# A change to a kernel

A Trainium2 kernel in Tile. Each change is traced through the code before it is run; then its result is given, and at the end why.

## The inputs

From the reference program:

~~~python
D_MODEL = 1024
BATCH = 1
SEQ = 256
DEPTH = 2
EPS = 1e-6
HEAD_DIM = 64
A_Q_HEADS = 8
A_KV_HEADS = 2
A_GROUP = A_Q_HEADS // A_KV_HEADS
WINDOW = 128
N_BUCKETS = 32
MAX_DISTANCE = 128
B_HEADS = 8
B_DK = 64
B_DV = 64
B_CONV = 4
CHUNK = 64
A_Q_W = A_Q_HEADS * HEAD_DIM
A_KV_W = A_KV_HEADS * HEAD_DIM
B_QK_W = B_HEADS * B_DK
B_V_W = B_HEADS * B_DV
B_QKV_W = 2 * B_QK_W + B_V_W
AB_SIZES = (A_Q_W, A_KV_W, A_KV_W, B_QKV_W, B_V_W, B_HEADS, B_HEADS)
AB_IN = sum(AB_SIZES)
AB_OUT = A_Q_W + B_V_W
LRU_WIDTH = D_MODEL
LRU_BLOCKS = 8
LRU_BW = LRU_WIDTH // LRU_BLOCKS
LRU_CONV = 4
LRU_C = 8.0
SC_WIDTH = D_MODEL // 2
SC_CONV = 3
CD_SIZES = (LRU_WIDTH, LRU_WIDTH, SC_WIDTH, SC_WIDTH, SC_WIDTH)
CD_IN = sum(CD_SIZES)
CD_OUT = LRU_WIDTH + SC_WIDTH
D_FF = 2816
N_EXPERTS = 8
TOP_K = 2
D_FF_EXPERT = 3584
N_EVEN = (DEPTH + 1) // 2
N_ODD = DEPTH // 2
kernel_name = 'hybrid_swa_deltanet_rglru_shortconv_moe'
~~~

The reference program's inputs, by name, type and shape:

~~~text
x: float32 [1, 256, 1024]
c: float32 [1, 1024]
rel_bias: float32 [32, 8]
ada_w: float32 [2, 1024, 6144]
ada_b: float32 [2, 6144]
norm_mix_w: float32 [2, 1024]
norm_ffn_w: float32 [2, 1024]
final_norm_w: float32 [1024]
ab_w_in: float32 [1, 1024, 2832]
attn_sinks: float32 [1, 8]
dn_conv_w: float32 [1, 4, 1536]
dn_a_log: float32 [1, 8]
dn_dt_bias: float32 [1, 8]
dn_norm_w: float32 [1, 64]
ab_w_out: float32 [1, 1024, 1024]
ffn_w_gate: float32 [1, 1024, 2816]
ffn_w_up: float32 [1, 1024, 2816]
ffn_w_down: float32 [1, 2816, 1024]
cd_w_in: float32 [1, 1024, 3584]
lru_conv_w: float32 [1, 4, 1024]
lru_conv_b: float32 [1, 1024]
lru_gate_a_w: float32 [1, 8, 128, 128]
lru_gate_a_b: float32 [1, 1024]
lru_gate_x_w: float32 [1, 8, 128, 128]
lru_gate_x_b: float32 [1, 1024]
lru_lambda: float32 [1, 1024]
sconv_w: float32 [1, 3, 512]
cd_w_out: float32 [1, 1536, 1024]
moe_router_w: float32 [1, 1024, 8]
moe_router_b: float32 [1, 8]
moe_w_gate: float32 [1, 8, 1024, 3584]
moe_w_up: float32 [1, 8, 1024, 3584]
moe_w_down: float32 [1, 8, 3584, 1024]
~~~

## The kernel

This version passes the check below. Parts that the changes do not touch are left out, as marked.

~~~python
import itertools
from contextlib import ExitStack
import numpy as np
import concourse.bass as bass
import concourse.tile as tile
from concourse import mybir
F32 = mybir.dt.float32
F32R = mybir.dt.float32r
BF16 = mybir.dt.bfloat16
I32 = mybir.dt.int32
AF = mybir.ActivationFunctionType
ALU = mybir.AluOpType
AX = mybir.AxisListType
PSUM = bass.MemoryType.PSUM
P = 128
T = 256
D = 1024
# ... lines 18 to 21 left out
NCH = FFE // 512
# ... lines 23 to 31 left out
COLS = dict(c=8, ada=96, nm=16, nf=16, dnc=48, lcw=32, lcb=8, gab=8, gxb=8, lam=8, scw=12)
# ... lines 33 to 37 left out
CONSTS = dict(ident=128, stri=128, slot=128, rev8=8, ones=128,
# ... lines 39 to 45 left out
def shape_constants():
# ... lines 47 to 53 left out
    put('ident', p == f)
# ... lines 55 to 74 left out
def layout(i):
    f = {k: np.asarray(v) for k, v in i.items()}
    A = {}
    A['x'] = f['x'].reshape(2, P, D).transpose(1, 0, 2)
# ... lines 79 to 81 left out
    parts = dict(ada=cols(f['ada_b']), c=cols(f['c']), nm=cols(f['norm_mix_w']), nf=cols(f['norm_ffn_w']),
# ... lines 83 to 85 left out
    A['colp'] = np.concatenate([parts[k] for k in COLS], axis=1)
    A['konst'] = shape_constants()
    A['rowp'] = np.concatenate([f['attn_sinks'].reshape(1, 8), f['dn_a_log'].reshape(1, 8),
                                f['dn_dt_bias'].reshape(1, 8), f['moe_router_b'].reshape(1, 8),
                                f['dn_norm_w'].reshape(1, 64)], axis=1)
    A['fnw'] = f['final_norm_w'].reshape(1, D)
    def blocks(w, n):
# ... lines 93 to 98 stand in the diff
    gt, bb, ab = w[:, 2304:2816], w[:, 2816:2824], w[:, 2824:2832]
    qa = qa.reshape(D, 2, 4, 64).transpose(0, 2, 1, 3).reshape(D, 512)
    gt = gt.reshape(D, 4, 2, 64).transpose(0, 2, 1, 3).reshape(D, 512)
    A['abs'] = blocks(np.concatenate([bb, ab] * 8, axis=1), 128)[0]
    A['abw'] = blocks(np.concatenate([ka, va, dk, dq, dv, qa], axis=1), 256)
    A['abg'] = blocks(gt, 256)
    wo = f['ab_w_out'][0]
    wa = wo[:512].reshape(2, 4, 64, D).transpose(1, 0, 2, 3).reshape(512, D)
    wd = wo[512:].reshape(4, 2, 64, D).transpose(1, 0, 2, 3).reshape(512, D)
    A['abo'] = np.concatenate([wa, wd], axis=0).reshape(4, 2, P, D).transpose(0, 2, 1, 3)
    dist = np.arange(P)[:, None] + P - np.arange(T)[None, :]
    idx = np.where((dist >= 0) & (dist < P), t5_bucket(dist), 32)
    tab = np.concatenate([f['rel_bias'], np.full((1, 8), -1e30, np.float32)], axis=0)
    A['bias'] = tab[idx].transpose(0, 2, 1)
    g = f['ffn_w_gate'][0].reshape(8, P, 11, 256)
    u = f['ffn_w_up'][0].reshape(8, P, 11, 256)
    A['fgu'] = np.stack([g, u], axis=0).transpose(3, 0, 2, 1, 4)
    A['fdn'] = f['ffn_w_down'][0].reshape(11, 2, P, D).transpose(0, 2, 1, 3)
    A['cdw'] = blocks(f['cd_w_in'][0], 256)
    A['cdo'] = f['cd_w_out'][0].reshape(6, 2, P, D).transpose(0, 2, 1, 3)
# ... lines 119 to 122 left out
        A[n] = f[s][0].reshape(NE, 2, 4, P, NCH, 512).transpose(0, 4, 1, 3, 2, 5)
    A['md'] = f['moe_w_down'][0].reshape(NE, NCH, 2, 2, P, D).transpose(0, 1, 2, 4, 3, 5)
    return {k: np.ascontiguousarray(v) for k, v in A.items()}
class K:
    def __init__(self, tc, A, out, dbg=None):
        self.tc, self.nc, self.A, self.out, self.dbg = tc, tc.nc, A, out, dbg or {}
# ... lines 129 to 131 left out
    def col(self, name, i, n=1):
        o = COFF[name][0] + i
        return self.colp[:, o:o + n]
    def kc(self, name):
        a, b = KOFF[name]
        return self.konst[:, a:b] if b <= NKEEP else self.konst0[:, a - NKEEP:b - NKEEP]
    def late(self):
        nc, A = self.nc, self.A
        nc.sync.dma_start(self.konst0, A['konst'][:, NKEEP:])
        nc.sync.dma_start(self.rowp, A['rowp'].to_broadcast([P, 96]))
        nc.sync.dma_start(self.konst[:, P:], A['konst'][:, P:NKEEP])
    def raw_tile(self):
        self.nraw = (self.nraw + 1) % (self.n1 + self.n3 + self.n2)
        pool = self.rawp if self.nraw < self.n1 else self.rawp3 if self.nraw < self.n1 + self.n3 else self.rawp2
        return pool.tile([P, 2048], F32, name="raw")
# ... lines 147 to 153 stand in the diff
            z = slice(a * b // n * i, a * b // n * (i + 1))
            self.nc.sync.dma_start(t[:, z], src.rearrange("p a b -> p (a b)")[:, z])
        return t[:, :a * b].rearrange("p (a b) -> p a b", a=a)
    def split(self, src):
        a, b = src.shape[1:]
        self.nhl = (self.nhl + 1) % (self.m1 + self.m2)
        pool = self.hlp if self.nhl < self.m1 else self.hlp2
        hi = pool.tile([P, 1024], F32R, name="hi")
        lo = pool.tile([P, 1024], F32R, name="lo")
        hv = hi[:, :a * b].rearrange("p (a b) -> p a b", a=a)
        lv = lo[:, :a * b].rearrange("p (a b) -> p a b", a=a)
        self.nc.scalar.copy(hv, src)
        n = 2 if self.fine else 1
        h = a // n if a > 1 else b // n
        for i in range(n):
            z = (slice(None), slice(i * h, i * h + h)) if a > 1 else (slice(None), slice(None), slice(i * h, i * h + h))
            self.nc.vector.tensor_tensor(lv[z], src[z], hv[z].bitcast(F32), op=ALU.subtract)
        return hv, lv
    def halves(self, src, by):
        r = self.raw(src)
        n = src.shape[1 if by == 'k' else 2] // 2
        for s in range(2):
            hs = slice(s * n, s * n + n)
            yield s, self.split(r[:, hs] if by == 'k' else r[:, :, hs])
    def mm3(self, ps, lhs, rhs, first, last):
        (lh, ll), (rh, rl) = lhs, rhs
        mm = self.nc.tensor.matmul
        mm(ps, lh, rh, start=first, stop=False)
        mm(ps, lh, rl, start=False, stop=False)
        mm(ps, ll, rh, start=False, stop=last)
    def ada_col(self, l, j, dst, plus1):
        nc = self.nc
        for u in range(4):
            raw = self.raw(self.A['adaw'][l * 24 + j * 4 + u])
            for h in range(2):
                q = 2 * u + h
                junk = self.ap.tile([P, D], BF16, name="ajunk", bufs=1)
                nc.vector.scalar_tensor_tensor(junk, raw[:, h], 1.0, self.crow, op0=ALU.mult, op1=ALU.mult,
                                               accum_out=dst[:, q:q + 1])
# ... lines 193 to 213 stand in the diff
        self.ada_col(l, j, v, plus1)
        self.row(dst, v)
    def row(self, dst, v):
        nc = self.nc
        for h in range(2):
            ps = self.psm.tile([P, 4, P], F32, name="ms")
            for q in range(4):
                nc.tensor.transpose(ps[:, q], v[:, h * 4 + q:h * 4 + q + 1].to_broadcast([P, P]), self.kc('ident'))
            nc.scalar.copy(dst[:, h * 512:h * 512 + 512], ps.rearrange("p q c -> p (q c)"))
    def table(self, f, after):
        self.nc.scalar.activation(self.dum, after, f, bias=self.one, scale=0.0)
    def rstd(self, pool, junk=None):
        nc = self.nc
        ss = pool.tile([P, 4], F32, name="ss")
        for t in range(2):
            for h in range(2):
                hs = slice(h * 512, h * 512 + 512)
                j = pool.tile([P, 512], F32, name="junk", tag="cv", bufs=2) if junk is None else junk
                nc.scalar.activation(j, self.x[:, t, hs], AF.Square, accum_out=ss[:, 2 * t + h:2 * t + h + 1])
        r = pool.tile([P, 2], F32, name="rstd")
        nc.vector.tensor_tensor(r, ss[:, 0:4:2], ss[:, 1:4:2], op=ALU.add)
# ... lines 235 to 262 stand in the diff
            nc.vector.tensor_tensor(lo[:, k], fk, hi[:, k].bitcast(F32), op=ALU.subtract)
        return hi, lo
    def proj_chan(self, units, xT, sink):
        for u, src in enumerate(units):
            ps = self.psp.tile([P, 2, T], F32, name="pj", bufs=3)
            for s, (hv, lv) in self.halves(src, 'c'):
                for k in range(8):
                    self.mm3(ps[:, s], (hv[:, k], lv[:, k]), (xT[0][:, k], xT[1][:, k]), k == 0, k == 7)
                if s == 1:
                    sink(u, ps)
                yield
    def residual(self, ps, t, h, grow, pool):
        nc = self.nc
        hs = slice(h * 512, h * 512 + 512)
        if pool is self.xtp:
            tmp = pool.tile([P, 512], F32, name="rtmp", tag=("xhi", "xlo")[h])
        else:
            tmp = pool.tile([P, 512], F32, name="rtmp", tag="Ub", bufs=2)
        nc.vector.tensor_tensor(tmp, ps, grow[:, hs], op=ALU.mult)
        nc.vector.tensor_tensor(self.x[:, t, hs], self.x[:, t, hs], tmp, op=ALU.add)
    def softplus_small(self, pool, y, shape, tag):
# ... lines 284 to 286 left out
        nc.scalar.activation(e, a, AF.Exp, scale=-1.0)
# ... lines 288 to 290 left out
        nc.vector.tensor_tensor(e, z, z, op=ALU.mult)
        nc.vector.tensor_scalar(q, e, 1.0 / 19.0, None, op0=ALU.mult)
        for m in range(17, 1, -2):
            nc.vector.scalar_tensor_tensor(q, q, 1.0 / m, e, op0=ALU.add, op1=ALU.mult)
        nc.vector.scalar_tensor_tensor(q, q, 1.0, z, op0=ALU.add, op1=ALU.mult)
# ... lines 296 to 302 stand in the diff
        M4 = [P, 2, 8, 64]
        H3 = [P, 8, 64]
        def cb():
            return self.psp.tile([P, 8, 64], F32, name="cb", bufs=4)
        def flat(ap):
            return ap.rearrange("p g c -> p (g c)")
        def conv_in(b, w0, tag, nrm):
            cv = wk.tile([P, 4, T], F32, name="cv", tag=tag, bufs=2 if tag == "cv" else 1)
            ss = []
# ... lines 312 to 324 stand in the diff
                nc.scalar.activation(cv[:, us], cv[:, us], AF.Silu)
                if nrm is not None:
                    sq = wk.tile([P, 2, T], F32, name="sq", tag="sq", bufs=2)
                    nc.scalar.activation(sq, cv[:, us], AF.Square)
                    if u == 0:
                        ss.append(cb())
                    sf = flat(ss[0])
                    for t in range(2):
                        for s in range(2):
                            o = t * 8 + (2 * u + s) * 2
                            nc.tensor.matmul(sf[:, o:o + 2], sq[:, s, t * P:(t + 1) * P], bones[:, 0:P:64],
                                             start=True, stop=True)
# ... lines 337 to 343 stand in the diff
        def small():
            hv, lv = self.split(self.raw(A['abs']))
            ps = self.psp.tile([P, 512], F32, name="pj", bufs=3)
            for k in range(8):
                self.mm3(ps[:, 0:T], (hv[:, k], lv[:, k]), (xT[0][:, k], xT[1][:, k]), k == 0, k == 7)
            abT = wk.tile([16, T], F32, name="abT", tag="Y", bufs=2)
            nc.scalar.copy(abT, ps[0:16, 0:T])
            pt = cb()
            for t in range(2):
                nc.tensor.transpose(flat(pt)[:, t * 16:t * 16 + 16], abT[:, t * P:(t + 1) * P], ident[0:16, 0:16])
            nc.vector.tensor_copy(ab.rearrange("p t h -> p (t h)"), flat(pt)[:, 0:32])
        def kv_sink(u, ps):
            nc.scalar.copy(kaT, ps[:, 0])
            vT = wk.tile([P, T], F32, name="vT", tag="pm0")
            nc.scalar.copy(vT, ps[:, 1])
            pt = cb()
            for t in range(2):
                nc.tensor.transpose(flat(pt)[:, t * P:(t + 1) * P], vT[:, t * P:(t + 1) * P], ident)
# ... lines 362 to 371 stand in the diff
        def qa_sink(u, ps):
            nc.scalar.copy(qaT[:, 2 * u:2 * u + 2], ps)
        gw = wk.tile([P, 2, 8, 64], F32, name="gw")
        def gate_proj():
            for u in range(2):
                ps = self.psp.tile([P, 2, 256], F32, name="pj", bufs=3)
                hs = slice(u * 4, u * 4 + 4)
                ws = list(self.halves(A['abg'][u], 'k'))
                for t in range(2):
                    ts_ = slice(t * P, (t + 1) * P)
                    for k in range(8):
                        hv, lv = ws[k // 4][1]
                        self.mm3(ps[:, t], (xT[0][:, k, ts_], xT[1][:, k, ts_]), (hv[:, k % 4], lv[:, k % 4]), k == 0, k == 7)
                    if t:
                        nc.scalar.activation(gw[:, :, hs], ps.rearrange("p t (h d) -> p t h d", d=64), AF.Silu)
                        nc.vector.tensor_tensor(gw[:, :, hs], gw[:, :, hs],
                                                self.rowp[:, None, None, 32:96].to_broadcast([P, 2, 4, 64]), op=ALU.mult)
                    yield
        oT = []
        def attention():
            rsum, mx8, neg, es = (wk.tile([P, 2, 8], F32, name=n) for n in ("rsum", "mx8", "neg", "es"))
            sinks = self.rowp[:, 0:8]
            bias = []
            for kv in range(2):
                for i2 in range(2):
                    bias.append(wk.tile([P, 2, T], F32, name=f"bias{kv}", tag=("sq", "cpad")[kv], bufs=2))
                    nc.scalar.dma_start(bias[-1], A['bias'][:, kv * 4 + i2 * 2:kv * 4 + i2 * 2 + 2])
            oT.append(self.xtp.tile([P, 8, T], F32R, name="ohi", tag="xhi"))
            oT.append(self.xtp.tile([P, 8, T], F32R, name="olo", tag="xlo"))
            rounds = [(kv, t) for kv in range(2) for t in range(2)]
            pms = {}
            def scores(kv, t):
# ... lines 404 to 408 left out
                for i2 in range(0, 4, 2):
                    lg = self.psp.tile([P, 2, nk], F32, name="pj", bufs=3)
                    for i in range(2):
                        nc.tensor.matmul(lg[:, i], qaT[e, i2 + i, t * P:(t + 1) * P], kaT[e, 0:nk], start=True, stop=True)
                    nc.vector.scalar_tensor_tensor(pm[:, i2:i2 + 2], lg, 0.125, bias[kv * 2 + i2 // 2][:, :, k0:],
                                                   op0=ALU.mult, op1=ALU.add)
                nc.vector.tensor_reduce(mx8[:, t, hs], pm, axis=AX.X, op=ALU.max)
                nc.vector.tensor_tensor(mx8[:, t, hs], mx8[:, t, hs], sinks[:, hs], op=ALU.max)
                nc.vector.tensor_scalar(neg[:, t, hs], mx8[:, t, hs], -1.0, None, op0=ALU.mult)
                nc.vector.tensor_tensor(es[:, t, hs], sinks[:, hs], mx8[:, t, hs], op=ALU.subtract)
                for i in range(4):
                    h = kv * 4 + i
                    nc.scalar.activation(pm[:, i], pm[:, i], AF.Exp, bias=neg[:, t, h:h + 1],
                                         accum_out=rsum[:, t, h:h + 1])
# ... lines 423 to 427 left out
                for i in range(4):
                    h = kv * 4 + i
                    nc.scalar.activation(pm[:, i], pm[:, i], AF.Copy, scale=rsum[:, t, h:h + 1])
            def values(kv, t):
                e = slice(kv * 64, kv * 64 + 64)
                pm = pms.pop((kv, t))
                pT = wk.tile([P, 2, 4, P], F32, name="pT", bufs=1)
                for s in range(t + 1):
                    pp = self.psp.tile([P, 4, P], F32, name="pj", bufs=3)
                    for i in range(4):
                        nc.tensor.transpose(pp[:, i], pm[:, i, s * P:(s + 1) * P], ident)
                    nc.scalar.copy(pT[:, s], pp)
                po = self.psp.tile([P, 4, P], F32, name="pj", bufs=3)
# ... lines 441 to 444 left out
                nc.scalar.copy(oT[0][e, 0:4, ts_], po[e])
                nc.vector.tensor_tensor(oT[1][e, 0:4, ts_], po[e], oT[0][e, 0:4, ts_].bitcast(F32), op=ALU.subtract)
            for i in range(5):
                if i < 4:
                    scores(*rounds[i])
                    yield
                if i:
                    values(*rounds[i - 1])
                    yield
        parts = dict(q=gq, v=gv, k=self.proj_chan([A['abw'][0]], xT, kv_sink),
                     a=self.proj_chan([A['abw'][7 + v] for v in range(2)], xT, qa_sink), g=gate_proj(), t=attention())
        def steps():
            for n in ORDER + "qvkagt":
                yield next(parts[n], None)
# ... lines 459 to 474 left out
        pg = self.psp.tile([P, 512], F32, name="cb", bufs=4)
# ... lines 476 to 514 left out
        nc.vector.tensor_tensor(brk, bf, rk, op=ALU.mult)
# ... lines 516 to 532 left out
        for hh, ps in enumerate(pair(kn, kn)):
# ... lines 534 to 576 left out
        for b, mname in ((8, 'mb8'), (16, 'mb16')):
            Ys = []
            for h in range(2):
                Ub = wk.tile(H3, F32, name="Ub", tag="Ub", bufs=2)
# ... lines 581 to 623 left out
        def turn(src, dsts):
            for t in range(2):
                kt = cb()
                for hp in range(4):
                    nc.tensor.transpose(kt.rearrange("p (q e) d -> p q (e d)", e=2)[:, hp],
                                        src[:, hp, t * P:(t + 1) * P], ident)
                for dst, v in dsts:
                    nc.vector.tensor_tensor(dst[:, t].rearrange("p q (e d) -> p (q e) d", e=2), kt,
                                            v[:, t * 8:t * 8 + 8, None].to_broadcast(H3), op=ALU.mult)
        kbe = wk.tile([P, 2, 4, P], F32, name="kbe")
        kdec = wk.tile([P, 2, 4, P], F32, name="kdec")
# ... lines 635 to 641 left out
        for hh, ps in enumerate(pair(kn, qn)):
# ... lines 643 to 740 left out
            ps = self.psp.tile([P, 4, P], F32, name="cb", bufs=4)
# ... lines 742 to 749 left out
        accs = [self.psp.tile([P, 512], F32, name="pj", bufs=3) for _ in range(3)]
        accs.append(self.psm.tile([P, 512], F32, name="ms"))
# ... lines 752 to 760 left out
    def out_proj(self, name, nblk, oT, grow, wk, accs, after=None):
# ... lines 762 to 781 left out
    def ffn(self, xT, g2, wk, fill):
        nc, A, tc = self.nc, self.A, self.tc
        with tc.tile_pool(name="psd", bufs=1, space=PSUM, reuse_waits="tile") as psd, \
# ... lines 785 to 795 left out
            for c in range(11):
                gu = [self.raw(A['fgu'][c, g]) for g in range(2)]
                rd = self.raw(A['fdn'][c])
                for s in range(2):
                    ps = psg.tile([P, 2, T], F32, name="gu")
                    cs = slice(s * P, (s + 1) * P)
                    for gi in range(2):
                        hv, lv = self.split(gu[gi][:, :, cs])
                        for k in range(8):
                            self.mm3(ps[:, gi], (hv[:, k], lv[:, k]), (xT[0][:, k], xT[1][:, k]), k == 0, k == 7)
                    hs_ = wk.tile([P, T], F32, name="hs", bufs=2)
# ... lines 807 to 823 left out
    def mixer_cd(self, xT, oT, wk):
        nc, A = self.nc, self.A
# ... lines 826 to 835 left out
            t = wk.tile([P, 2, n + T], F32, name=name, tag="pad", bufs=2)
# ... lines 837 to 839 left out
        def xc_sink(u, ps):
# ... lines 841 to 844 left out
            pad = padded("xpad", 3)
            nc.scalar.copy(pad[:, :, 3:], ps)
            q0 = 2 * u
            for s in range(2):
                q = q0 + s
                nc.scalar.activation(xc[:, q], ps[:, s], AF.Identity, bias=self.col('lcb', q),
                                     scale=self.col('lcw', 24 + q))
# ... lines 852 to 854 left out
            pr = self.psp.tile([P, 2, T], F32, name="cb", bufs=4)
            pi = self.psp.tile([P, 2, T], F32, name="cb", bufs=4)
# ... lines 857 to 864 left out
            us = slice(q0, q0 + 2)
            nc.vector.tensor_tensor(ii[:, us], ii[:, us], xc[:, us], op=ALU.mult)
        run(0, 4, xc_sink)
        def lru():
# ... lines 869 to 872 left out
            for u in range(4):
                us = slice(2 * u, 2 * u + 2)
# ... lines 875 to 902 left out
        def hd_sink(u, ps):
            pad = padded("spad", 2)
# ... lines 905 to 920 left out
        for _ in between:
# ... lines 922 to 931 left out
        ps = self.psm.tile([P, 512], F32, name="ms")
# ... lines 933 to 936 left out
    def logits(self, wk, pool):
        nc = self.nc
        hT = wk.tile([P, 2, 8, P], F32, name="hT", tag="lt")
        pl = self.psm.tile([P, 512], F32, name="ms")
        ss = wk.tile([P, 4], F32, name="ss")
        todo = [(t, h) for t in range(2) for h in range(2)]
        turned = []
        def turn():
            t, h = todo.pop(0)
            xt = self.x[:, t, h * 512:h * 512 + 512]
            ps = self.psp.tile([P, 4, P], F32, name="pj", bufs=3)
            for kk in range(4):
                nc.tensor.transpose(ps[:, kk], xt[:, kk * P:(kk + 1) * P], self.kc('ident'))
            (nc.scalar.copy if todo else nc.vector.tensor_copy)(hT[:, t, 4 * h:4 * h + 4], ps)
            j = wk.tile([P, 512], F32, name="junk", tag="cv", bufs=2)
            nc.scalar.activation(j, xt, AF.Square, accum_out=ss[:, 2 * t + h:2 * t + h + 1])
            turned.append((t, h))
        def times():
            t, h = turned.pop(0)
            for k in range(4 * h, 4 * h + 4):
                self.logit_last = nc.tensor.matmul(pl[:, t * 8:t * 8 + 8], hT[:, t, k], self.arw[:, k],
                                                   start=k == 0, stop=k == 7).ins
# ... lines 959 to 969 left out
        nc.scalar.activation(r, r, AF.Sqrt, bias=self.eps, scale=1.0 / D)
# ... lines 971 to 979 left out
                self.nc.tensor.matmul(ps, self.kc('ident'), self.x[:, 0, 0:512], start=True, stop=True)
    def route(self, wk, psg):
        nc, kc = self.nc, self.kc
# ... lines 983 to 1013 left out
        ps = self.psp.tile([P, 512], F32, name="ms")
# ... lines 1015 to 1028 left out
        nc.vector.tensor_reduce(nge, ge, axis=AX.X, op=ALU.add)
# ... lines 1030 to 1034 left out
        nc.vector.tensor_reduce(ie, pe, axis=AX.X, op=ALU.add)
# ... lines 1036 to 1104 left out
        ps = self.psp.tile([P, 512], F32, name="ms")
# ... lines 1106 to 1109 left out
                    nc.tensor.transpose(o[:, t * P:(t + 1) * P], po(t), self.kc('ident'))
                else:
                    nc.tensor.matmul(o[:, t * P:(t + 1) * P], po(t), self.kc('ident'), start=True, stop=True)
# ... lines 1113 to 1137 left out
    def gather_full(self, wk, X, a, xf):
        nc = self.nc
        c = (NE - NF) * HALF + a * P
        if xf is None:
            for e in (a, a + 1):
                X[e] = [wk.tile([P, 8, P], F32R, name=n, bufs=2) for n in ("xeh", "xel")]
        for k in range(8):
            ps = self.psp.tile([P, 2, P], F32, name="ms")
# ... lines 1146 to 1156 left out
    def expert_split(self, wk, X, e, xf):
        X[e] = [wk.tile([P, 8, P], F32R, name=n, bufs=2) for n in ("xeh", "xel")]
# ... lines 1159 to 1166 left out
        ps = self.slots(lambda t: self.po_of(e, t), e, CAP[e])
# ... lines 1168 to 1174 left out
    def moe(self, wk, psg, psd):
        nc, A = self.nc, self.A
        fs = [(e, c) for e in range(NF) for c in range(NCH)]
        hs = [(e, c) for e in range(NF, NE) for c in range(NCH)]
# ... lines 1179 to 1184 left out
        ident = self.kc('ident')
        X = {}
        units, parts, pend = [], {}, []
# ... lines 1188 to 1201 left out
        def load(u):
            while len(pend) <= u:
                name, i, a = units[len(pend)]
                e, c = chunks[i]
                src = A[name][bass.ds(self.expert[e], 1), c, a].rearrange("e p k f -> p (e k) f")
# ... lines 1207 to 1217 left out
        def proj(name, i):
            e = chunks[i][0]
            for a in range(2):
                for s, j in enumerate(unit(name, i, a)):
                    def step(j=j, a=a, s=s):
# ... lines 1223 to 1232 left out
                        hv, lv = parts.pop(j)
# ... lines 1234 to 1238 left out
        def down(i):
            e, c = chunks[i]
            for a in range(2):
                for s, j in enumerate(unit('md', i, a)):
                    def step(j=j, a=a, s=s):
                        k = a * 2 + s
                        first, last = c == 0 and k == 0, c == NCH - 1 and k == 3
# ... lines 1246 to 1257 left out
                        hv, lv = parts.pop(j)
# ... lines 1259 to 1271 left out
        def turn(i):
            h = st[i]
            ps = self.psp.tile([P, 4, P], F32, name="ms")
            for q in range(2 if half(i) else 4):
                nc.tensor.transpose(ps[:, q], h[:, q * P:(q + 1) * P], ident)
            yield
            if half(i):
                st[i] = wk.tile([P, 2, P], F32, name="hq", bufs=1)
                nc.scalar.copy(st[i], ps[:, 0:2])
                return
            hh = wk.tile([P, 4, P], F32R, name="hh", bufs=1)
            nc.scalar.copy(hh, ps)
            yield
            hl = wk.tile([P, 4, P], F32R, name="hl", bufs=1)
            nc.vector.tensor_tensor(hl, ps, hh.bitcast(F32), op=ALU.subtract)
            st[i] = (hh, hl)
        def scatter(e):
            pT, gs = X[e][-2:]
            def scale(a, g2):
# ... lines 1291 to 1305 left out
                        ps = self.psp.tile([P, 512], F32, name="ms")
# ... lines 1307 to 1327 left out
                    ps = self.psp.tile([P, 512], F32, name="ms")
# ... lines 1329 to 1405 left out
    def final_norm(self, wk, add=None):
        nc = self.nc
        ss = wk.tile([P, 4], F32, name="ss")
        r = wk.tile([P, 2], F32, name="rstd")
        junk = wk.tile([P, 512], F32, name="junk", tag="sg")
        for t in range(2):
            rt = r[:, t:t + 1]
            for h in range(2):
                if add:
                    add(t, h)
                nc.scalar.activation(junk, self.x[:, t, h * 512:h * 512 + 512], AF.Square, accum_out=ss[:, 2 * t + h:2 * t + h + 1])
            nc.vector.tensor_tensor(rt, ss[:, 2 * t:2 * t + 1], ss[:, 2 * t + 1:2 * t + 2], op=ALU.add)
            nc.scalar.activation(rt, rt, AF.Sqrt, bias=self.eps, scale=1.0 / D)
            nc.vector.reciprocal(rt, rt)
            o = wk.tile([P, D], F32, name="ofin", tag="xeh", bufs=2)
# ... lines 1421 to 1424 left out
    def overflow(self, wk, psg):
        nc, A, tc = self.nc, self.A, self.tc
        ident = self.kc('ident')
        top = nc.values_load(self.cnti[0:1, 8:9], min_val=0, max_val=T + P)
        with tc.If(top > P):
            hn = self.hn = [self.raw_tile().bitcast(F32R).rearrange("p (t d) -> p t d", t=2) for _ in range(2)]
            x3 = self.raw_tile().rearrange("p (t d) -> p t d", t=2)
            nc.sync.dma_start(x3, self.x3)
            for t in range(2):
                nc.scalar.activation(hn[0][:, t], x3[:, t], AF.Copy, scale=self.r2[:, t:t + 1])
                nc.vector.scalar_tensor_tensor(hn[1][:, t], x3[:, t], self.r2[:, t:t + 1], hn[0][:, t].bitcast(F32),
                                               op0=ALU.mult, op1=ALU.subtract)
            for e in range(NE):
                cnt = nc.values_load(self.cnti[0:1, e:e + 1], min_val=0, max_val=T)
                with tc.If(cnt > CAP[e]):
# ... lines 1440 to 1442 left out
                    for t in range(2):
                        nc.vector.tensor_tensor(pv[:, t], self.kc('slot'), pos[:, t:t + 1].to_broadcast([P, P]), op=ALU.is_equal)
                    ps = self.slots(lambda t: pv[:, t].bitcast(F32), e, P)
                    pT = wk.tile([P, T], F32, name="opT", tag="yl", bufs=1)
                    nc.scalar.copy(pT, ps[:, 0:T])
# ... lines 1448 to 1450 left out
                    for k4 in range(2):
                        ps = self.psp.tile([P, 4, P], F32, name="ms")
# ... lines 1453 to 1455 left out
                    ya = wk.tile([P, D], F32, name="oya", tag="xel", bufs=2)
                    nc.vector.memset(ya, 0.0)
                    with tc.For_i(0, NCH, 1) as c:
                        hg = []
                        for name in ('mg', 'mu'):
                            p = psg.tile([P, 512], F32, name="gu")
                            for a in range(2):
                                w = self.raw(A[name][bass.ds(self.expert[e], 1), bass.ds(c, 1), a].rearrange("e c p k f -> p (e c k) f"), self.rawp2)
                                for k in range(4):
                                    nc.tensor.matmul(p, xe[:, a * 4 + k], w[:, k], start=a + k == 0, stop=a * 4 + k == 7)
                            hg.append(p)
# ... lines 1467 to 1470 left out
                        p = self.psp.tile([P, 4, P], F32, name="ms")
                        for q in range(4):
                            nc.tensor.transpose(p[:, q], h[:, q * P:(q + 1) * P], ident)
# ... lines 1474 to 1476 left out
                        for a in range(2):
                            w = self.raw(A['md'][bass.ds(self.expert[e], 1), bass.ds(c, 1), a].rearrange("e c p k f -> p (e c k) f"), self.rawp2)
# ... lines 1479 to 1485 left out
                    for i in range(2):
                        hs = slice(i * 512, i * 512 + 512)
                        nc.vector.scalar_tensor_tensor(ya[:, hs], ya[:, hs], gs, self.g2[:, hs], op0=ALU.mult, op1=ALU.mult)
                        for t in range(2):
                            p = self.psp.tile([P, 512], F32, name="ms")
                            nc.tensor.matmul(p, pT[:, t * P:(t + 1) * P], ya[:, hs], start=True, stop=True)
                            nc.vector.tensor_tensor(self.x[:, t, hs], self.x[:, t, hs], p, op=ALU.add)
            self.final_norm(wk)
    def go(self, stop=None):
        tc, nc, A = self.tc, self.nc, self.A
        es = ExitStack()
        with es:
            cp = es.enter_context(tc.tile_pool(name="cp", bufs=1))
            self.nraw, self.n1, self.n2, self.n3 = -1, 5, 0, 0
            self.count = 0
            self.nhl, self.m1, self.m2 = -1, 4, 0
            self.fine = True
            self.rawp = es.enter_context(tc.tile_pool(name="rawp", bufs=5))
            self.hlp = es.enter_context(tc.tile_pool(name="hlp", bufs=4))
            self.gps = es.enter_context(ExitStack())
            self.gp = self.gps.enter_context(tc.tile_pool(name="growp", bufs=2))
            self.aps = es.enter_context(ExitStack())
            self.ap = self.aps.enter_context(tc.tile_pool(name="adap", bufs=1))
            self.x = cp.tile([P, 2, D], F32, name="x")
# ... lines 1510 to 1513 left out
            self.crow = self.ap.tile([P, D], F32, name="crow")
# ... lines 1515 to 1519 left out
            self.cc = self.gp.tile([P, 8], F32, name="cc", bufs=1)
            self.table(AF.Silu, self.one)
            nc.scalar.activation(self.cc, self.col('c', 0, 8), AF.Silu)
# ... lines 1523 to 1525 left out
            self.b8 = self.kc('b8')
            self.body(es, cp, stop)
    def body(self, es, cp, stop):
        tc, nc, A = self.tc, self.nc, self.A
        g1 = self.gp.tile([P, D], F32, name="grow")
        Ac = cp.tile([P, 8], F32, name="Ac", bufs=2)
        shc = cp.tile([P, 8], F32, name="shc", bufs=2)
        with tc.tile_pool(name="xtp", bufs=1, reuse_waits="tile") as self.xtp, tc.tile_pool(name="psm", bufs=1, space=PSUM) as self.psm:
            self.row(self.crow, self.cc)
            with tc.tile_pool(name="wk", bufs=1, reuse_waits="tile") as wk, \
# ... lines 1536 to 1548 stand in the diff
                xT = self.norm_T(wk, Ac2, shc2)
            cpm = es.enter_context(tc.tile_pool(name="cpm", bufs=1, side="right", reuse_waits="tile"))
            cp2 = es.enter_context(tc.tile_pool(name="cp2", bufs=1, side="right", reuse_waits="tile"))
            self.n2, self.m2 = 4, 4
            with tc.tile_pool(name="rawpf", bufs=self.n2, side="right", reuse_waits="tile") as self.rawp2, \
                    tc.tile_pool(name="hlpf", bufs=self.m2, side="right", reuse_waits="tile") as self.hlp2, tc.tile_pool(name="wkf", bufs=1, reuse_waits="tile") as wk:
                g2 = self.gp.tile([P, D], F32, name="grow")
                g1b = self.gp.tile([P, D], F32, name="grow")
                Ac = cp.tile([P, 8], F32, name="Ac", bufs=2)
                shc = cp.tile([P, 8], F32, name="shc", bufs=2)
                self.A2c = cp2.tile([P, 8], F32, name="A2c")
                self.sh2c = cp2.tile([P, 8], F32, name="sh2c")
                self.g2 = cpm.tile([P, D], F32, name="g2m")
                fill = {1: lambda: self.ada_row(0, 5, g2), 3: lambda: self.ada_col(1, 1, Ac, self.col('nm', 8, 8)),
                        5: lambda: self.ada_col(1, 0, shc, None), 7: lambda: self.ada_row(1, 2, g1b),
                        8: lambda: self.ada_col(1, 4, self.A2c, self.col('nf', 8, 8)),
                        9: lambda: self.ada_col(1, 3, self.sh2c, None),
                        10: lambda: self.ada_row(1, 5, self.g2)}
                self.ffn(xT, g2, wk, fill)
# ... lines 1568 to 1575 left out
        with tc.tile_pool(name="xtp", bufs=1, reuse_waits="tile") as self.xtp, tc.tile_pool(name="psm", bufs=1, space=PSUM) as self.psm, \
                tc.tile_pool(name="wk", bufs=1, reuse_waits="tile") as wk, \
                tc.tile_pool(name="psp", bufs=3, space=PSUM, reuse_waits="tile") as self.psp:
            oT = [self.xtp.tile([P, 12, T], F32R, name=n) for n in ("ohi", "olo")]
            xT = self.norm_T(wk, Ac, shc, ("lt", "li"))
            self.mixer_cd(xT, oT, wk)
            self.route_weights(cp2)
            accs = [self.psp.tile([P, 512], F32, name="cb", bufs=4) for _ in range(4)]
            logits = self.logits(wk, cp2)
            for _ in self.out_proj('cdo', 6, oT, g1b, self.xtp, accs, next(logits)):
                pass
            for _ in logits:
                pass
            self.x3 = dram.tile([P, 2, D], F32, name="x3")
# ... lines 1590 to 1594 left out
        with tc.tile_pool(name="mp", bufs=1, reuse_waits="tile") as self.mp, tc.tile_pool(name="psd0", bufs=1, space=PSUM, reuse_waits="tile") as psd0, \
# ... lines 1596 to 1598 left out
                tc.tile_pool(name="psp2", bufs=2, space=PSUM, reuse_waits="tile") as self.psp:
# ... lines 1600 to 1609 left out
def kernel(**inputs):
# ... lines 1611 to 1613 left out
    arrays, A = {}, {}
    for name, a in layout(inputs).items():
        arrays["in_" + name] = a
        A[name] = nc.dram_tensor("in_" + name, a.shape, mybir.dt.from_np(a.dtype), kind="ExternalInput").ap()
    out = nc.dram_tensor("out", (T, D), F32, kind="ExternalOutput").ap()
# ... lines 1619 to 1621 left out
    return r.results[0]["out"].reshape(1, T, D)
~~~

## The check

Each version is built for the chip and then run in the instruction-level simulator with its race detector on. The run must end, and the outputs must be finite and agree with the reference within bounds. A version can fail by a data race, a semaphore race, a deadlock, NaN or inf, wrong values, a read of memory that it has not written, or a refusal by the build. The simulator fills memory that was never written with NaN and refuses most reads of bytes that still belong to an earlier tile. Tile gives a tile its slot at its first write; tiles of one tag take their slots in the order in which the code first writes them, while other ready work may be reordered; a deadlock over slots is found when the kernel is built. The race detector takes semaphore waits and drains, with what follows from them, as order. Queue order serves between TensorE's matmuls and transposes, except in the row-tile case below; on another engine it does not order a compute instruction's write after an earlier compute instruction's read, whatever the distance. It also counts as data races, when nothing orders them, two engines on one PSUM bank and 32-partition quadrant, reads included; two matmuls from different row tiles of one tiling mode into one bank and quadrant; and two Pool instructions in which different Q7 cores both read or both write the same 16 partitions, the cores being counted from each operand's start partition. A wait on an engine's compute instruction covers its earlier compute instructions. Most reads of SBUF or PSUM bytes last written under another tensor's name are refused, padding included.

## Change 1, to the kernel above

~~~diff
--- before.py
+++ after.py
@@ -93,6 +93,7 @@
         kt = w.shape[0] // P
         return w.reshape(kt, P, -1, n).transpose(2, 1, 0, 3)
     A['adaw'] = f['ada_w'].reshape(2, D, 24, 2, P).transpose(0, 2, 4, 3, 1).reshape(48, P, 2, D)
+    A['adaf'] = blocks(f['ada_w'][0][:, :2 * D], 256)
     w = f['ab_w_in'][0]
     qa, ka, va = w[:, :512], w[:, 512:640], w[:, 640:768]
     dq, dk, dv = w[:, 768:1280], w[:, 1280:1792], w[:, 1792:2304]
@@ -147,7 +148,7 @@
     def raw(self, src, pool=None, n=1):
         t = self.raw_tile() if pool is None else pool.tile([P, 2048], F32, name="raw")
         self.count += 1
-        if self.count == 10:
+        if self.count == 11:
             self.late()
         a, b = src.shape[1:]
         for i in range(n):
@@ -193,21 +194,92 @@
         nc.vector.tensor_tensor(dst, dst, self.col('ada', l * 48 + j * 8, 8), op=ALU.add)
         if plus1 is not None:
             nc.vector.scalar_tensor_tensor(dst, dst, 1.0, plus1, op0=ALU.add, op1=ALU.mult)
-    def ada_first(self, A, sh):
+    def ada_first(self, wk, u, A, sh, sums):
         nc = self.nc
-        nc.sync.dma_start(self.x, self.A['x'])
-        for u in range(4):
-            z = slice(2 * u, 2 * u + 2)
-            for j, dst in ((1, A), (0, sh)):
-                raw = self.raw(self.A['adaw'][j * 4 + u])
-                for h in range(2):
-                    junk = self.ap.tile([P, D], BF16, name="ajunk", bufs=1)
-                    nc.vector.scalar_tensor_tensor(junk, raw[:, h], 1.0, self.crow, op0=ALU.mult, op1=ALU.mult,
-                                                   accum_out=dst[:, 2 * u + h:2 * u + h + 1])
-                nc.vector.tensor_tensor(dst[:, z], dst[:, z], self.col('ada', j * 8 + 2 * u, 2), op=ALU.add)
-                if j:
-                    nc.vector.scalar_tensor_tensor(A[:, z], A[:, z], 1.0, self.col('nm', 2 * u, 2), op0=ALU.add, op1=ALU.mult)
-            yield
+        ps = self.psp.tile([P, 512], F32, name="cb", bufs=4)
+        sb = wk.tile([P, 512], F32, name="asum", tag="kaT")
+        pc = self.psp.tile([P, 512], F32, name="cb", bufs=4)
+        z = slice(2 * u, 2 * u + 2)
+        for i, (j, dst) in enumerate(((1, A), (0, sh))):
+            raw = self.first_raw.pop(0)
+            h = slice(i * 256, i * 256 + 256)
+            for k in range(8):
+                q = slice(k % 4 * 32, k % 4 * 32 + 32)
+                nc.tensor.matmul(ps[q, h], self.cc[:, k:k + 1].to_broadcast([P, 32]), raw[:, k], start=k < 4, stop=k >= 4)
+            nc.scalar.copy(sb[:, h], ps[:, h])
+            for c in range(2 * i, 2 * i + 2):
+                nc.tensor.matmul(pc[:, c:c + 1], sb[:, c * P:(c + 1) * P], sums, start=True, stop=True)
+            nc.vector.tensor_tensor(dst[:, z], pc[:, 2 * i:2 * i + 2], self.col('ada', j * 8 + 2 * u, 2), op=ALU.add)
+            if j:
+                nc.vector.scalar_tensor_tensor(A[:, z], A[:, z], 1.0, self.col('nm', 2 * u, 2), op0=ALU.add, op1=ALU.mult)
+    def first(self, wk, A, sh):
+        nc, W = self.nc, self.A
+        nc.sync.dma_start(self.x, W['x'])
+        todo = [W['adaf'][4], W['adaf'][0], W['abw'][1], W['adaf'][5], W['adaf'][1], W['abw'][2],
+                W['adaf'][6], W['adaf'][2], W['adaf'][7], W['adaf'][3]]
+        self.first_raw, units = [], []
+        def fetch(n):
+            for _ in range(n):
+                src = todo.pop(0)
+                (units if len(todo) in (7, 4) else self.first_raw).append(self.raw(src))
+        fetch(5)
+        sums = wk.tile([P, 1], F32, name="sums")
+        nc.vector.tensor_reduce(sums, self.kc('ident')[:, 0:P:32], axis=AX.X, op=ALU.add)
+        r = self.rstd(wk)
+        xs = [wk.tile([P, D], F32, name=f"xs{t}", tag=tg) for t, tg in enumerate(("kbe", "kdec"))]
+        for h in range(2):
+            hs = slice(h * 512, h * 512 + 512)
+            nc.scalar.activation(xs[0][:, hs], self.x[:, 0, hs], AF.Copy, scale=r[:, 0:1])
+            nc.vector.tensor_scalar(xs[1][:, hs], self.x[:, 1, hs], r[:, 1:2], None, op0=ALU.mult)
+        hi = self.xtp.tile([P, 8, T], F32R, name="xhi", tag="xhi")
+        lo = self.xtp.tile([P, 8, T], F32R, name="xlo", tag="xlo")
+        ps = [self.psp.tile([P, 512], F32, name="pj", bufs=3)[:, 0:T] for _ in range(3)]
+        ps.append(self.psm.tile([P, 512], F32, name="ms")[:, 0:T])
+        w = []
+        turned = {}
+        def turn(k):
+            turned[k] = self.psp.tile([P, T], F32, name="cb", bufs=4)
+            for t in range(2):
+                nc.tensor.transpose(turned[k][:, t * P:(t + 1) * P], xs[t][:, k * P:(k + 1) * P], self.kc('ident'))
+        def tile_(k):
+            p = turned.pop(k)
+            fk = wk.tile([P, T], F32, name="fk", tag="Ub", bufs=2)
+            nc.scalar.activation(hi[:, k], p, AF.Identity, bias=sh[:, k:k + 1], scale=A[:, k:k + 1])
+            nc.vector.tensor_scalar(fk, p, A[:, k:k + 1], sh[:, k:k + 1], op0=ALU.mult, op1=ALU.add)
+            nc.vector.tensor_tensor(lo[:, k], fk, hi[:, k].bitcast(F32), op=ALU.subtract)
+        def halves(u):
+            for s in range(2):
+                w.append(self.split(units[u][:, :, s * P:s * P + P]))
+        def times(k, us):
+            for u in us:
+                for i in (2 * u, 2 * u + 1):
+                    hv, lv = w[i]
+                    self.mm3(ps[i], (hv[:, k], lv[:, k]), (hi[:, k], lo[:, k]), k == 0, k == 7)
+        with self.tc.manual_schedule():
+            self.ada_first(wk, 0, A, sh, sums)
+            fetch(2)
+            turn(0), turn(1)
+            tile_(0), tile_(1)
+            halves(0)
+            fetch(1)
+            times(0, (0,)), times(1, (0,))
+            self.ada_first(wk, 1, A, sh, sums)
+            fetch(2)
+            turn(2), turn(3)
+            tile_(2), tile_(3)
+            times(2, (0,)), times(3, (0,))
+            halves(1)
+            for k in range(4):
+                times(k, (1,))
+            self.ada_first(wk, 2, A, sh, sums)
+            turn(4), turn(5)
+            tile_(4), tile_(5)
+            times(4, (0, 1)), times(5, (0, 1))
+            turn(6), turn(7)
+            self.ada_first(wk, 3, A, sh, sums)
+            tile_(6), tile_(7)
+            times(6, (0,)), times(7, (0,)), times(6, (1,)), times(7, (1,))
+        return (hi, lo), (ps[:2], ps[2:])
     def ada_row(self, l, j, dst, plus1=None):
         nc = self.nc
         v = self.ap.tile([P, 8], F32, name="vcol", bufs=2)
@@ -235,28 +307,23 @@
         nc.scalar.activation(r, r, AF.Sqrt, bias=self.eps, scale=1.0 / D)
         nc.vector.reciprocal(r, r)
         return r
-    def norm_T(self, pool, Acol, shcol, tags=("kbe", "kdec"), busy=False, before=None):
+    def norm_T(self, pool, Acol, shcol, tags=("kbe", "kdec")):
         nc = self.nc
         r = self.rstd(pool)
         xs = [pool.tile([P, D], F32, name=f"xs{t}", tag=tg) for t, tg in enumerate(tags)]
         for h in range(2):
             hs = slice(h * 512, h * 512 + 512)
             nc.scalar.activation(xs[0][:, hs], self.x[:, 0, hs], AF.Copy, scale=r[:, 0:1])
-            if busy:
-                nc.scalar.activation(xs[1][:, hs], self.x[:, 1, hs], AF.Copy, scale=r[:, 1:2])
-            else:
-                nc.vector.tensor_scalar(xs[1][:, hs], self.x[:, 1, hs], r[:, 1:2], None, op0=ALU.mult)
+            nc.vector.tensor_scalar(xs[1][:, hs], self.x[:, 1, hs], r[:, 1:2], None, op0=ALU.mult)
         hi = self.xtp.tile([P, 8, T], F32R, name="xhi", tag="xhi")
         lo = self.xtp.tile([P, 8, T], F32R, name="xlo", tag="xlo")
         for k in range(8):
-            if before:
-                before(k)
             ps = self.psp.tile([P, T], F32, name="cb", bufs=4)
             for t in range(2):
                 nc.tensor.transpose(ps[:, t * P:(t + 1) * P], xs[t][:, k * P:(k + 1) * P], self.kc('ident'))
             fk = pool.tile([P, T], F32, name="fk", tag="Ub", bufs=2)
             nc.scalar.activation(hi[:, k], ps, AF.Identity, bias=shcol[:, k:k + 1], scale=Acol[:, k:k + 1])
-            if k in ((0, 1, 2, 3) if busy else (1, 4, 7)):
+            if k in (1, 4, 7):
                 nc.scalar.activation(fk, ps, AF.Identity, bias=shcol[:, k:k + 1], scale=Acol[:, k:k + 1])
             else:
                 nc.vector.tensor_scalar(fk, ps, Acol[:, k:k + 1], shcol[:, k:k + 1], op0=ALU.mult, op1=ALU.add)
@@ -296,7 +363,7 @@
         nc.vector.tensor_scalar(a, y, 0.0, None, op0=ALU.max)
         nc.vector.scalar_tensor_tensor(q, q, 2.0, a, op0=ALU.mult, op1=ALU.add)
         return q
-    def mixer_ab(self, xT, wk, g1, Ac2, shc2):
+    def mixer_ab(self, xT, begun, wk, g1, Ac2, shc2):
         nc, A = self.nc, self.A
         kc = self.kc
         ident, bones = kc('ident'), kc('bones')
@@ -312,13 +379,17 @@
             def sink(u, ps):
                 pad = wk.tile([P, 2, 259], F32, name="cpad", bufs=2)
                 nc.gpsimd.memset(pad[:, :, 0:3], 0.0)
-                nc.scalar.copy(pad[:, :, 3:], ps)
+                if b:
+                    nc.scalar.copy(pad[:, :, 3:], ps)
                 us = slice(2 * u, 2 * u + 2)
                 for s in range(2):
                     q = 2 * u + s
+                    p = ps[:, s] if b else ps[s]
+                    if not b:
+                        nc.scalar.copy(pad[:, s, 3:], p)
                     def w(tap):
                         return self.col('dnc', tap * 12 + w0 * 4 + q)
-                    nc.scalar.activation(cv[:, q], ps[:, s], AF.Copy, scale=w(3))
+                    nc.scalar.activation(cv[:, q], p, AF.Copy, scale=w(3))
                     for tap in range(3):
                         nc.vector.scalar_tensor_tensor(cv[:, q], pad[:, s, tap:tap + T], w(tap), cv[:, q],
                                                        op0=ALU.mult, op1=ALU.add)
@@ -337,7 +408,7 @@
                     if u == 1:
                         nc.scalar.activation(nrm, sf[:, 0:16], AF.Sqrt, bias=self.eps)
                         nc.vector.reciprocal(nrm, nrm)
-            return cv, self.proj_chan([A['abw'][1 + 2 * b + v] for v in range(2)], xT, sink)
+            return cv, sink if b == 0 else self.proj_chan([A['abw'][1 + 2 * b + v] for v in range(2)], xT, sink)
         va = wk.tile([P, 2, P], F32, name="va")
         ab = wk.tile([P, 2, 16], F32, name="ab")
         kaT = wk.tile([P, T], F32, name="kaT")
@@ -362,10 +433,10 @@
             nc.scalar.copy(va.rearrange("p t c -> p (t c)"), flat(pt)[:, 0:T])
         rk = wk.tile([P, 16], F32, name="rk")
         rq = wk.tile([P, 16], F32, name="rq")
-        kn, gk = conv_in(0, 1, "kn", rk)
+        kn, sink = conv_in(0, 1, "kn", rk)
+        for u in range(2):
+            sink(u, begun[u])
         small()
-        for _ in gk:
-            pass
         qn, gq = conv_in(1, 0, "qn", rq)
         vc, gv = conv_in(2, 2, "cv", None)
         qaT = wk.tile([P, 4, T], F32, name="qaT", tag="DB")
@@ -1536,13 +1607,8 @@
                     tc.tile_pool(name="psp", bufs=3, space=PSUM, reuse_waits="tile") as self.psp:
                 Ac2 = cp.tile([P, 8], F32, name="Ac", bufs=2)
                 shc2 = cp.tile([P, 8], F32, name="shc", bufs=2)
-                first = self.ada_first(Ac, shc)
-                next(first)
-                def before(k):
-                    if k % 2 == 0:
-                        next(first, None)
-                xT = self.norm_T(wk, Ac, shc, busy=True, before=before)
-                self.mixer_ab(xT, wk, g1, Ac2, shc2)
+                xT, begun = self.first(wk, Ac, shc)
+                self.mixer_ab(xT, begun, wk, g1, Ac2, shc2)
                 self.dump('x1', self.x)
                 if stop == 'ab':
                     return
~~~

### Trace

**Step 1. Hunks in order.**
- `layout`: new DRAM array `adaf`, `blocks(...,256)` of the first 2048 columns of `ada_w[0]`.
- `raw`: `late()` now fires at `self.count == 11` instead of 10.
- `ada_first` becomes a matmul version with two "cb" banks, `asum` (tag kaT) and `sums`.
- New `first`: ten raw loads, `xs` in kbe/kdec, hi/lo in xhi/xlo, three "pj" banks and one "ms", all mostly under `manual_schedule`.
- `norm_T`: loses `busy` and `before`.
- `mixer_ab`: takes `begun`; for b == 0 the sink reads `ps[s]`, two separate banks.
- `conv_in` returns the bare sink for b == 0; the two sink calls now stand before `small()`.
- `body`: calls `first`, passes `begun`.

**Step 2. Is `adaf` indexed as `adaw` was?** `w` is [1024, 2048], so `reshape(8, P, -1, 256).transpose(2, 1, 0, 3)` gives [8, 128, 8, 256]. Block n, `[p, k, f]`, is row k·128+p, column 256n+f. The old `adaw[j*4+u]`, half h, held column 256(4j+u)+128h+p. With j=1 the new code uses blocks 4+u, with j=0 block u: `todo` begins `adaf[4], adaf[0]`. Same columns.

**Step 3. Does the popping separate ada blocks from abw blocks?** The length after each pop runs 9, 8, 7, 6, 5, 4, 3, 2, 1, 0. Lengths 7 and 4 belong to entries 3 and 6, `abw[1]` and `abw[2]`. So `units` is [abw1, abw2] and `first_raw` receives 4,0,5,1,6,2,7,3. Each `ada_first` pops scale, then shift. Fetch counts 5+2+1+2 = 10 exhaust the list.

**Step 4. Raw slots: five.** `fetch(5)` fills relative slots 0–4 with adaf4, adaf0, abw1, adaf5, adaf1. After `ada_first` 0 has read slots 0 and 1, `fetch(2)` puts abw2 and adaf6 there. `halves(0)` reads abw1, then `fetch(1)` puts adaf2 in slot 2. `ada_first` 1 reads slots 3 and 4, then adaf7 and adaf3 go there. Every reuse follows its last reader in code order, so no slot cycle arises.

**Step 5. The matmul sum.** For k = 0, q = 0:32, start; k = 3, q = 96:128, start; k = 4, q = 0:32, accumulates; k = 7 ends at 96:128. The PSUM page gives a zero region of one bank by the quadrants written, so the four starts do not clear one another. At i = 1 the starts clear bits left by i = 0, whose groups are already complete; data stays. All tiles span K = 128, so these are column tiles, not different row tiles. Every row of quadrant q holds the sum of k = q and q+4. `sums` reduces ident columns 0, 32, 64, 96, so it is 1 at those four partitions; `pc` therefore adds the four quadrants once each. Column c = 2i+h matches `pc[:, 2*i:2*i + 2]`. The values are right.

**Step 6. Bank use.** "cb" 4 + "pj" 3 + "ms" 1 = 8 banks. cb order: ada0 takes a,b; turns 0,1 take c,d; ada1 a,b; turns 2,3 c,d after tiles 0,1; ada2 a,b; turns 4,5 c,d; turns 6,7 a,b after ada2's last reads; ada3 c,d after tiles 4,5. Nothing waits on a later instruction. The four projection accumulators each have their own bank, so interleaving units 0 and 1 clears nothing wrongly.

**Step 7. hi/lo split slots.** `halves(0)` and `halves(1)` make four pairs, and `hlp` has four. They stay live until the final `times`; no fifth split comes before `small()`. Closed by `self.m1, self.m2 = -1, 4, 0`.

**Step 8. Tile order in `first`.** `tile_(0), tile_(1)` read columns 0,1 of A and sh, written by `ada_first` 0 with z = 0:2; the last pair reads 6:8 from `ada_first` 3. `times(k, (1,))` for k = 0..3 starts after `halves(1)`; units see k = 0..7 in order with one start and one stop. `begun` gives the sink `ps[0]`, `ps[1]`, then `ps[2]`, `ps[3]`, which are channels 2u+s. Correct.

**Step 9. When does `late()` now run?** `late` is the printed writer of `konst0`, `rowp` and `konst[:, P:NKEEP]`. Only the first P columns of `konst`, `ident`, lie outside it; their load is in left-out lines. Before the change, by printed calls: `ada_first` made eight raws, `small()` the ninth (`abs`), and `proj_chan`'s first `halves` the tenth. That tenth call issued `late()` before the k sink ran.

After the change: `first` makes raws 1 to 10, none of which is 11. `mixer_ab` then executes `for u in range(2): sink(u, begun[u])`, and no `raw` occurs in it. Only afterwards does `small()` call `self.raw(A['abs'])`, the eleventh, which triggers `late()`.

**Step 10. Does the sink need anything from `late()`?** The k sink has `nrm = rk`, so it issues `nc.tensor.matmul(sf[:, o:o + 2], sq[...], bones[:, 0:P:64], ...)`. `bones` is `kc('bones')`, a separate entry from `ident`, and `ident=128` fills the first 128 columns of CONSTS. So `bones` lies at column P or beyond, in `konst[:, P:]` or `konst0`. Both are written first by `late()`, which in code order follows these matmuls. Tile derives dependencies from that order: the DMA becomes a write after the read, so it cannot be moved ahead. The moving operand is then memory that nothing wrote.

Could a raw in the left-out lines of `go` shift the count by one? The printed lines show none, and the verdict rests on those.

**Step 11. Remaining places.** `cpad` pad columns 3: are filled per s before the taps read them. `cc` stays in `gp`. `asum` enlarges the kaT slot by 1 KiB; `kaT` itself is written later by `kv_sink`. These are harmless.

**Step 12. Weighing.** The arithmetic, slots and banks hold. The one fault is certain on every schedule by the printed lines: `bones` is read before its load. The forecast is a read of never-written memory. The remaining doubt is a raw call in unseen lines.

Verdict before the run: it reads memory that it has not written, or goes out of bounds (chance of passing: 8 in 100).

### Result

The version read memory that it had not written, or went out of bounds.

~~~text
RuntimeError: Attempt to read data for sbuf tensor konst0_73 (id: 9) accessed memory that's uninitialized
~~~

## Trying a fix

Steps 9 and 10 found it: `konst0_73` is the `konst0` that `late()` fills, and the k sink's read of `bones` precedes raw 11. The load must precede the sink; count 10 does that, whereas moving `small()` up would queue its "pj" tile behind unread accumulators.

~~~diff
--- before.py
+++ after.py
@@ -149,5 +149,5 @@
         t = self.raw_tile() if pool is None else pool.tile([P, 2048], F32, name="raw")
         self.count += 1
-        if self.count == 11:
+        if self.count == 10:
             self.late()
         a, b = src.shape[1:]
~~~

The tenth raw is the last load in `first`, `adaf[3]`, so `late()` writes `konst0`, `rowp` and the rest of `konst` before either sink is called, and the sink's matmul waits for that load. The three DMAs now fall inside `manual_schedule`, behind loads whose slots are freed by earlier code, so no cycle is seen. The column-tile sums and the five-slot ring, not yet checked by values, remain the larger risk. Chance of passing: 83 in 100.

The patched version passed the check.

The pass confirms that loading `konst0` at the tenth raw, inside `manual_schedule`, closes no slot cycle, and that the outputs, which rest on the matmul sums, agree with the reference within bounds; the patched version was not run on a chip. It cures the fault and gives up only the raised threshold: `late()`'s DMAs are now issued ahead of the `adaf[3]` load. The trigger still depends on a call count, so another added raw could shift it. No hunk was tested alone.

## Why change 1 failed

The deciding rule, no read before a write, is in the check; the order comes from the code, where Tile can make a read wait only for a write that stands before it. Before the change, eight raws in `ada_first` and one in `small()` made the first `proj_chan` raw the tenth, so `late()` preceded the sink.

A chip would be exposed too (not run): the matmul would take whatever bytes SBUF held in place of `bones`, and `rk` could be wrong.

The trace in hindsight. The trace reached this cause. Steps 9 and 10 decided it, and both hold.

Step 10 left open whether `bones` lies in `konst[:, P:]` or `konst0`; the message points to the second, though it does not name the reader. Step 9 rested on no raw standing in the left-out lines of `go`; the failure at count 11 and the pass at count 10 agree with that. No second fault was named, and none showed. The patched version keeps the matmul sums, bank order and slot order that steps 4 to 8 examined.

To carry over. When a load is triggered by a call counter, and a change alters the number or order of the counted calls, the count that triggers it, or the place of a reader, recount to the trigger and compare its place with the first reader of every tile that load writes.
